# A change to a kernel

A Trainium2 kernel in raw Bass. Each change is traced through the code before it is run; then its result is given, and at the end why.

## The inputs

From the reference program:

~~~python
D_MODEL = 1024
BATCH = 1
SEQ = 512
DEPTH = 1
HG_HEADS = 8
HG_DK = 128
HG_DV = D_MODEL // HG_HEADS
HG_KWIDTH = HG_HEADS * HG_DK
HG_VWIDTH = HG_HEADS * HG_DV
HG_CHUNK = 64
AT_Q_HEADS = 16
AT_KV_HEADS = 4
AT_HEAD_DIM = D_MODEL // AT_Q_HEADS
AT_GROUP = AT_Q_HEADS // AT_KV_HEADS
WINDOW = 128
AT_BLOCK = WINDOW
AT_QWIDTH = AT_Q_HEADS * AT_HEAD_DIM
AT_KVWIDTH = AT_KV_HEADS * AT_HEAD_DIM
N_EXPERTS = 32
TOP_K = 4
D_FF_EXPERT = D_MODEL
SWIGLU_LIMIT = 7.0
SWIGLU_ALPHA = 1.702
MOE_BLOCK = 128
NORM_EPS = 1e-5
IN_SIZES = (HG_KWIDTH, HG_KWIDTH, HG_KWIDTH, HG_VWIDTH, HG_VWIDTH, AT_QWIDTH, AT_KVWIDTH, AT_KVWIDTH, D_MODEL, D_MODEL)
IN_WIDTH = sum(IN_SIZES)
IN_SPLITS = tuple(int(c) for c in np.cumsum(IN_SIZES)[:-1])
kernel_name = 'hybrid_hgrn2_swa_moe_encoder_block'
_drawn_inputs = setup_inputs
def setup_inputs(seed: int = 0) -> dict:
    key = jax.random.key(seed)
    ks = jax.random.split(key, 16)
    f32 = jnp.float32
    def nrm(k, shape, scale):
        return scale * jax.random.normal(k, shape, f32)
    x = jax.random.normal(ks[0], (BATCH, SEQ, D_MODEL), f32)
    norm_mix_gain = 1.0 + nrm(ks[1], (DEPTH, D_MODEL), 0.01)
    w_in = nrm(ks[2], (DEPTH, D_MODEL, IN_WIDTH), D_MODEL ** -0.5)
    hg_lb_fwd = nrm(ks[3], (DEPTH + 1, HG_KWIDTH), 0.1)
    hg_lb_bwd = nrm(ks[4], (DEPTH + 1, HG_KWIDTH), 0.1)
    hg_norm_gain = 1.0 + nrm(ks[5], (DEPTH, HG_DV), 0.01)
    attn_sink = nrm(ks[6], (DEPTH, AT_Q_HEADS), 0.5)
    w_out = nrm(ks[7], (DEPTH, D_MODEL, D_MODEL), D_MODEL ** -0.5)
    norm_ffn_gain = 1.0 + nrm(ks[8], (DEPTH, D_MODEL), 0.01)
    w_router = nrm(ks[9], (DEPTH, D_MODEL, N_EXPERTS), D_MODEL ** -0.5)
    b_router = nrm(ks[10], (DEPTH, N_EXPERTS), 0.01)
    w_up_gate = nrm(ks[11], (DEPTH, N_EXPERTS, D_MODEL, 2 * D_FF_EXPERT), D_MODEL ** -0.5)
    b_up_gate = nrm(ks[12], (DEPTH, N_EXPERTS, 2 * D_FF_EXPERT), 0.01)
    w_down = nrm(ks[13], (DEPTH, N_EXPERTS, D_FF_EXPERT, D_MODEL), D_FF_EXPERT ** -0.5)
    b_down = nrm(ks[14], (DEPTH, N_EXPERTS, D_MODEL), 0.01)
    final_norm_gain = 1.0 + nrm(ks[15], (D_MODEL,), 0.01)
    return {'x': x, 'norm_mix_gain': norm_mix_gain, 'w_in': w_in, 'hg_lb_fwd': hg_lb_fwd,
            'hg_lb_bwd': hg_lb_bwd, 'hg_norm_gain': hg_norm_gain, 'attn_sink': attn_sink,
            'w_out': w_out, 'norm_ffn_gain': norm_ffn_gain, 'w_router': w_router,
            'b_router': b_router, 'w_up_gate': w_up_gate, 'b_up_gate': b_up_gate,
            'w_down': w_down, 'b_down': b_down, 'final_norm_gain': final_norm_gain}
def setup_inputs(seed=0):
    import zlib
    import numpy as np
    out = dict(_drawn_inputs(seed))
    spreads = {}
    factors = {'hg_lb_fwd': 3.345,
     'hg_lb_bwd': 3.364,
     'hg_norm_gain': 2.938,
     'b_up_gate': 8.0,
     'b_down': 8.0,
     'final_norm_gain': 5.719}
    for name, (base, spread) in spreads.items():
        noise = np.random.default_rng([zlib.crc32(name.encode()), seed]).standard_normal(out[name].shape)
        drawn = base * np.exp(spread * noise) if base else spread * noise
        out[name] = __import__('jax').numpy.asarray(drawn.astype(out[name].dtype))
    for name, factor in factors.items():
        out[name] = (out[name] * factor).astype(out[name].dtype)
    return out
~~~

## The kernel

This version passes the check below. Parts that the changes do not touch are left out, as marked.

~~~python
from contextlib import ExitStack
import numpy as np
import concourse.bass as bass
from concourse import mybir
F32, F32R, BF16 = mybir.dt.float32, mybir.dt.float32r, mybir.dt.bfloat16
I32, U32 = mybir.dt.int32, mybir.dt.uint32
ALU, ACT, AX = mybir.AluOpType, mybir.ActivationFunctionType, mybir.AxisListType
P = 128
T, D = 512, 1024
NT, KD = T // P, D // P
NH = 8
CH = 64
NCH = T // CH
QH, KVH, DH = 16, 4, 64
# ... lines 15 to 20 stand in the diff
MAXOVER = T * TOPK // BLK - 1
LIMIT, ALPHA = 7.0, 1.702
# ... lines 23 to 25 left out
C_Q, C_FF, C_FB, C_V, C_G = 0, D, 2 * D, 3 * D, 4 * D
C_AQ = 5 * D
# ... lines 28 to 59 left out
def build(nc, x, norm_mix_gain, w_in, hg_lb_fwd, hg_lb_bwd, hg_norm_gain, attn_sink, w_out,
# ... lines 61 to 69 left out
    def sb(name, shape, dt=F32):
        size = int(np.prod(shape[1:])) * (2 if dt == BF16 else 4)
        t = nc.alloc_sbuf_tensor_at(name, shape, dt, offset=at[0])
        at[0] += -(-size // 32) * 32
        return t
# ... lines 75 to 123 left out
    assert at[0] <= 229368, at[0]
    at[0] = front_work
# ... lines 126 to 137 stand in the diff
    hres = sb("hres", [P, NT, D])
    bias = sb("bias", [3 * NE, 3 * D], BF16)
    tab = sb("tab", [P, NE * NB, 2], I32)
# ... lines 141 to 145 left out
    done = sb("done", [P, 1])
# ... lines 147 to 179 left out
    xTH = sb("xTH", [P, KD, P], F32R)
    xTL = sb("xTL", [P, KD, P], F32R)
    gcl = sb("gcl", [P, FF]); ucl = sb("ucl", [P, FF]); sg = sb("sg", [P, FF]); actv = sb("actv", [P, FF])
    aTH = sb("aTH", [P, KD, P], F32R)
    aTL = sb("aTL", [P, KD, P], F32R)
# ... lines 185 to 194 left out
    bank = [nc_psum[:, i * 512:(i + 1) * 512] for i in range(8)]
    def sem(name):
        return nc.alloc_semaphore(name)
    def sems(name, n):
        return [sem(f"{name}{i}") for i in range(n)]
    ident = cst[:, K_ID:K_TF]
    gain_mix = [vecs[:, R_NG + k:R_NG + k + 1] for k in range(KD)]
    def mm3(ps, lh, ll, rh, rl, start, stop):
        nc.tensor.matmul(ps, lh, rh, start=start, stop=False)
        nc.tensor.matmul(ps, lh, rl, start=False, stop=False)
# ... lines 205 to 211 stand in the diff
    vecT_done, vec_ready, lb_step, lb_exp = sem("vecT_done"), sem("vec_ready"), sem("lb_step"), sem("lb_exp")
    zeroed = sem("zeroed")
    w_hi, w_lo, proj_done = sem("w_hi"), sem("w_lo"), sem("proj_done")
    kd_ready, av_ready = sem("kd_ready"), sem("av_ready")
    th_ready, f_ready, k_ready, ln_ready, cum_ready = sem("th_ready"), sem("f_ready"), sem("k_ready"), sem("ln_ready"), sem("cum_ready")
    q_ready, ec_ready, dc_ready, qk_ready = sem("q_ready"), sem("ec_ready"), sem("dc_ready"), sem("qk_ready")
    kT_done, kt_ready, sc_done, sc_ready = sem("kT_done"), sem("kt_ready"), sem("sc_done"), sem("sc_ready")
    U_done, st_ready, o_done = sem("U_done"), sem("st_ready"), sem("o_done")
    tht_ready, v_ready, ts_free, G1_step, G1_ready, vab_ready = sem("tht_ready"), sem("v_ready"), sem("ts_free"), sem("G1_step"), sem("G1_ready"), sem("vab_ready")
    osq_ready, oms_step, osd_ready, ors_ready, og_ready, mg_ready = sem("osq_ready"), sem("oms_step"), sem("osd_ready"), sem("ors_ready"), sem("og_ready"), sem("mg_ready")
    aq_ready, kcur_ready, vcur_ready = sem("aq_ready"), sem("kcur_ready"), sem("vcur_ready")
    s_done, s_ready, mx_ready, nm_ready, p_ready = sem("s_done"), sem("s_ready"), sem("mx_ready"), sem("nm_ready"), sem("p_ready")
    pT_done, pT_ready, att_done = sem("pT_done"), sem("pT_ready"), sem("att_done")
    se_ready, l_step, att_step, ma_ready = sem("se_ready"), sem("l_step"), sem("att_step"), sem("ma_ready")
    mT_done, mh_done, ml_done = sem("mT_done"), sem("mh_done"), sem("ml_done")
    wo_done, h_in, h_ready = sem("wo_done"), sem("h_in"), sem("h_ready")
    sq1, ms1, sd1, rs1, xr_ready, x2_out = sem("sq1"), sem("ms1"), sem("sd1"), sem("rs1"), sem("xr_ready"), sems("x2_out", 2)
    b_in, b_step = sem("b_in"), sem("b_step")
# ... lines 230 to 237 stand in the diff
    g_ready, ucl_ready, sg_ready, t_ready, act_ready = sem("g_ready"), sem("ucl_ready"), sem("sg_ready"), sem("t_ready"), sem("act_ready")
    aT_done, aTh_ready, aTl_ready = sem("aT_done"), sem("aTh_ready"), sem("aTl_ready")
    y_ready, y_out, experts_done = sem("y_ready"), sem("y_out"), sem("experts_done")
    yk_in, acc_step, sq2, ms2, sd2, rs2, fin_ready, out_done = sems("yk_in", 2), sem("acc_step"), sem("sq2"), sem("ms2"), sem("sd2"), sem("rs2"), sem("fin_ready"), sems("out_done", 2)
    nsink_ready, pay_ready, ixs_ready = sem("nsink_ready"), sem("pay_ready"), sem("ixs_ready")
    fg_in, ng_in = sem("fg_in"), sem("ng_in")
# ... lines 244 to 251 left out
    def at_head(fn, eng, first=True):
        fn(0, True, False)
# ... lines 254 to 268 stand in the diff
            eng.wait_ge(over_out, 16)
        n = eng.value_load(regs_in[0:1, 0:1], min_val=0, max_val=MAXOVER)
        with eng.If(n > 0):
            with eng.Fori(0, MAXOVER) as j:
                with eng.If(n > j):
                    if needs_code:
                        code = eng.value_load(over_list[bass.ds(j, 1), 0:1], min_val=0, max_val=NE * NB - 1)
# ... lines 276 to 280 left out
    with nc.Block() as block:
        @block.sync
        def _(sp):
# ... lines 284 to 292 left out
            def load_block(slot, col, free):
                src = w_in_t[:, :, bass.ds(col, P)] if not isinstance(col, int) else w_in_t[:, :, col:col + P]
# ... lines 295 to 297 left out
                sp.dma_start(fraw[:, slot, :, :], src).then_inc(fraw_in[slot], 16)
# ... lines 299 to 302 left out
            with sp.Fori(1, NH) as h:
                for b in range(8):
                    col = sp.snap(h * P + block_cols[b])
                    load_block(b % 4, col, sp.to_reg(8 * h + (PRE_B + b - 3)))
# ... lines 307 to 330 stand in the diff
            for r in range(3):
                sp.dma_start(braw[r * NE:(r + 1) * NE, 0:2 * FF], b_up_gate[0]).then_inc(b_in, 16)
# ... lines 333 to 342 stand in the diff
            sp.wait_ge(rT_done, NT * 2)
            sp.dma_start(wr[:, :, :], w_router[0].rearrange("(k p) n -> p k n", p=P)).then_inc(wr_in, 16)
            sp.dma_start(brb[:, :], b_router.to_broadcast([P, NE])).then_inc(wr_in, 16)
            sp.wait_ge(fill_ready, 1)
            sp.dma_start(slots.rearrange("(p c) t -> p (c t)", p=P), fill[:, :]).then_inc(fill_out, 16)
            sp.wait_ge(slot_out, 16 * NT * TOPK)
# ... lines 349 to 378 stand in the diff
                if j >= 2:
# ... lines 380 to 391 left out
        def _(pe):
# ... lines 393 to 396 left out
            for k in range(KD):
                for j in range(NT):
                    if k == 0:
                        pe.wait_ge(xn0, j + 1)
                    last = nc.tensor.transpose(bank[k][:, j * P:(j + 1) * P], xt[:, j, k * P:(k + 1) * P], ident)
                last.then_inc(xt_done, 1)
            def project_cols(g, slot, split, ready, bank_sem, bank_n):
# ... lines 404 to 406 left out
                for k in range(KD):
                    last = mm3(bank[g % 2], wsH[:, slot, k, :], wsL[:, slot, k, :], xnH[:, k, :], xnL[:, k, :],
                               k == 0, k == KD - 1)
                last.then_inc(proj_done, 1)
            def project_tokens(g, j, nblk, ready, bank_sem, bank_n):
# ... lines 412 to 415 left out
                for k in range(KD):
                    last = mm3(ps, xnH[:, k, tok], xnL[:, k, tok], tsH[:, k, 0:nblk, :], tsL[:, k, 0:nblk, :],
# ... lines 418 to 426 left out
            def updates(h):
                pe.wait_ge(vab_ready, 2 * h + 2)
                for d, (kt, U) in enumerate(((ktF, U4), (ktB, U6))):
# ... lines 430 to 436 left out
                    for j in range(NT):
                        last = nc.tensor.matmul(U[:, 2 * j:2 * j + 2, :], kt[:, j, :], vab[:, j, :, :],
# ... lines 439 to 469 left out
            def attend(h, us):
                for u in us:
# ... lines 472 to 479 left out
                    for i in range(len(tiles)):
                        last = nc.tensor.transpose(bank[2 + a][:, i * P:(i + 1) * P], sbuf_p[:, a, i * P:(i + 1) * P], ident)
                    last.then_inc(pT_done, 1)
                for u in us:
# ... lines 484 to 490 left out
                    for i, t in enumerate(tiles):
                        last = nc.tensor.matmul(bank[7][:, n * P + a * DH:n * P + (a + 1) * DH], pTs[:, a, i, :],
                                                vcur[:, t, :], start=i == 0, stop=i == len(tiles) - 1)
                    last.then_inc(att_done, 1)
            def keys_and_chunk_scores(h, d):
# ... lines 496 to 501 left out
                for j in range(NT):
                    last = nc.tensor.transpose(bank[2][:, j * P:(j + 1) * P], ki[:, j * P:(j + 1) * P], ident)
# ... lines 504 to 506 left out
                for j in range(NT):
                    tok = slice(j * P, (j + 1) * P)
                    last = nc.tensor.matmul(bank[3][:, tok], ki[:, tok], qd[:, tok], start=True, stop=True)
# ... lines 510 to 535 left out
                keys_and_chunk_scores(h, 1)
# ... lines 537 to 542 stand in the diff
                    pe.wait_ge(ml_done, k - 5)
                elif k == 0:
                    pe.wait_ge(mg_ready, NH)
                for j in range(NT):
                    last = nc.tensor.transpose(bank[b_][:, j * P:(j + 1) * P], merged[:, j, k * P:(k + 1) * P], ident)
# ... lines 548 to 562 stand in the diff
                    b_ = 2 * (j % 2) + half
# ... lines 564 to 567 left out
                    for k in range(4 * half, 4 * half + 4):
                        last = nc.tensor.transpose(bank[b_][:, (k % 4) * P:(k % 4 + 1) * P], xr[:, j % 2, k * P:(k + 1) * P], ident)
                    last.then_inc(rT_done, 1)
            pe.wait_ge(rT_ready, 2 * NT)
            pe.wait_ge(wr_in, 32)
            for j in range(NT):
                for k in range(KD):
                    last = nc.tensor.matmul(bank[4][:, j * NE:(j + 1) * NE], rT[:, k, j * P:(j + 1) * P], wr[:, k, :],
# ... lines 576 to 578 left out
            for j in range(NT + 1):
                tiles = list(range(min(j, NT)))
                ps = bank[5][:, j * NE:(j + 1) * NE]
                for n_, t in enumerate(tiles):
                    last = nc.tensor.matmul(ps, cst[:, K_ON:K_ON + P], msk[:, t, :], start=n_ == 0,
                                            stop=j == NT and n_ == NT - 1)
                if j < NT:
                    last = nc.tensor.matmul(ps, cst[:, K_LT:K_LT + P], msk[:, j, :], start=not tiles, stop=True)
            last.then_inc(pos_done, 1)
            def x_part(i):
                pe.wait_ge(xg_in, 16 * i + 16)
                if first(i):
                    pe.wait_ge(xg_zero, 1)
                for b_ in range(2):
# ... lines 593 to 599 stand in the diff
                if first(i):
                    pe.wait_ge(b_step, BIAS_STEPS)
                for n in range(4):
# ... lines 603 to 613 stand in the diff
                for b_ in range(2):
# ... lines 615 to 621 stand in the diff
                for n in range(2):
# ... lines 623 to 636 stand in the diff
            a_part(0, 4)
            with pe.Fori(1, NE - 1) as i:
                up_part(i)
                pe.wait_ge(aTl_ready, 2 * i)
                x_part(i + 1)
                down_part(i - 1)
                a_part(i, 2 * i + 4)
            up_part(NE - 1)
            down_part(NE - 2)
            a_part(NE - 1, 2 * NE)
            down_part(NE - 1)
# ... lines 648 to 656 stand in the diff
            A = nc.scalar.activation
            for j in range(NT):
# ... lines 659 to 661 left out
                A(junk[:, :], xt[:, j, :], ACT.Square, accum_out=stat[:, j:j + 1]).then_inc(sq0, 1)
            for j in range(NT):
                act.wait_ge(ms0, j + 1)
                A(stat[:, 8 + j:9 + j], stat[:, 4 + j:5 + j], ACT.Sqrt).then_inc(sd0, 1)
# ... lines 666 to 735 left out
            def head(h, is_first, is_last):
# ... lines 737 to 789 left out
                A(att[:, 32:40], att[:, 24:32], ACT.Exp).then_inc(se_ready, 1)
# ... lines 791 to 793 left out
                evac_kT(h, 1)
# ... lines 795 to 820 stand in the diff
                    act.wait_ge(x2_out[j % 2], 16)
                    act.wait_ge(rT_done, 2 * (j - 2) + 2)
                A(xr[:, j % 2, :], hres[:, j, :], ACT.Square, accum_out=stat[:, 16 + j:17 + j]).then_inc(sq1, 1)
                act.wait_ge(ms1, j + 1)
                A(stat[:, 24 + j:25 + j], stat[:, 20 + j:21 + j], ACT.Sqrt).then_inc(sd1, 1)
            for j in range(NT):
                for half in range(2):
                    n = 2 * j + half
                    act.wait_ge(rT_done, n + 1)
                    A(rT[:, 4 * half:4 * half + 4, j * P:(j + 1) * P],
                      bank[2 * (j % 2) + half].rearrange("p (k t) -> p k t", k=4), ACT.Copy).then_inc(rT_ready, 1)
# ... lines 832 to 897 stand in the diff
                if j >= 2:
                    act.wait_ge(out_done[j % 2], 16)
                A(fin[:, j % 2, :], acc[:, j % 2, :], ACT.Square, accum_out=stat[:, 32 + j:33 + j]).then_inc(sq2, 1)
                act.wait_ge(ms2, j + 1)
                A(stat[:, 40 + j:41 + j], stat[:, 36 + j:37 + j], ACT.Sqrt).then_inc(sd2, 1)
        @block.vector
        def _(dve):
# ... lines 905 to 959 left out
            def states(h, d):
                U, S, dc = ((nc_psum[:, 4 * 512:6 * 512], SF, dcF), (nc_psum[:, 6 * 512:8 * 512], SB, dcB))[d]
                U = U.rearrange("p (n v) -> p n v", n=NCH)
# ... lines 963 to 1118 left out
            at_head(head, dve)
            states(NH - 1, 0)
# ... lines 1121 to 1142 stand in the diff
                    V.tensor_tensor(hs, hs, bank[2 * j + n], ALU.add).then_inc(h_ready, 1)
            for j in range(NT):
                dve.wait_ge(sq1, j + 1)
                V.tensor_scalar(stat[:, 20 + j:21 + j], stat[:, 16 + j:17 + j], 1.0 / D, EPS, ALU.mult, ALU.add).then_inc(ms1, 1)
# ... lines 1147 to 1207 left out
            def x_low(i):
                for b_ in range(2):
                    dve.wait_ge(xTh_ready, 2 * i + b_ + 1)
                    V.tensor_tensor(xTL[:, 4 * b_:4 * b_ + 4, :], bank[6 + b_].rearrange("p (k s) -> p k s", k=4),
                                    xTH[:, 4 * b_:4 * b_ + 4, :].bitcast(F32), ALU.subtract).then_inc(xTl_ready, 1)
            def a_low(i):
                for b_ in range(2):
# ... lines 1215 to 1222 stand in the diff
                V.tensor_scalar(ucl[:, :], hu[:, FF:2 * FF], LIMIT, -LIMIT, ALU.min, ALU.max).then_inc(ucl_ready, 1)
            def swiglu(i):
# ... lines 1225 to 1229 left out
                dve.wait_ge(sg_ready, i + 1)
                if not first(i):
# ... lines 1232 to 1274 stand in the diff
                    dve.wait_ge(fin_ready, j - 1)
                dve.wait_ge(yk_in[j % 2], 64 * (j // 2 + 1))
# ... lines 1277 to 1290 left out
        def _(gp):
            G = nc.gpsimd
# ... lines 1293 to 1297 left out
            for kv in range(KVH):
                src, dst = (slice(0, DH), slice(DH, P)) if kv % 2 == 0 else (slice(DH, P), slice(0, DH))
# ... lines 1300 to 1311 left out
            def kv_of(h):
# ... lines 1313 to 1315 left out
                src = kdup[:, kv, :] if isinstance(h, int) else kdup[:, bass.ds(kv, 1), :].rearrange("p o t -> p (o t)")
# ... lines 1317 to 1320 left out
            def head(h, is_first, is_last):
# ... lines 1322 to 1331 left out
                G.tensor_copy(vab[0:CH, :, 0, :], vv[0:CH, :, :]).then_inc(vab_ready, 1)
                gp.wait_ge(zeroed, 3)
                gp.wait_ge(vab_ready, 2 * h + 1)
                G.tensor_copy(vab[CH:P, :, 1, :], vv[CH:P, :, :]).then_inc(vab_ready, 1)
# ... lines 1336 to 1338 left out
            gp.wait_ge(zeroed, 3)
# ... lines 1340 to 1345 stand in the diff
                ins.then_inc(b_step, 1)
                step[0] += 1
                gp.wait_ge(b_step, step[0])
            for part in range(3):
                own = slice(part * NE, (part + 1) * NE)
                chain(G.tensor_copy(bias[own, :], braw[own, :]))
                for later in range(part + 1, 3):
                    own2 = slice(later * NE, (later + 1) * NE)
# ... lines 1354 to 1359 stand in the diff
                pv = pay[:, :, :].rearrange("p (j k) c -> p j k c", k=TOPK)
                G.iota(pv[:, :, k, 0], pattern=[[P, NT]], base=0, channel_multiplier=1).then_inc(pay_ready, 1)
                G.iota(pv[:, :, k, 1], pattern=[[P, NT]], base=k * T, channel_multiplier=1).then_inc(pay_ready, 1)
# ... lines 1363 to 1377 left out
            def gather(i, code):
                if not first(i):
                    gp.wait_ge(xT_done, 2 * i)
                src = tab[:, code, :] if isinstance(code, int) else tab[:, bass.ds(code, 1), :].rearrange("p o c -> p (o c)")
                G.tensor_copy(ixg[:, :], src).then_inc(ix_ready, 1)
                n = i + 1 if isinstance(i, int) else gp.to_reg(i + 1)
                gp.wait_ge(x2_out[0], 32)
                gp.wait_ge(ix_ready, n)
                gp.indirect_dma_start(xg[:, :], None, x2d, bass.IndirectOffsetOnAxis(ap=ixg[:, 0:1], axis=0),
                                      bounds_check=last_token, oob_is_err=False).then_inc(xg_in, 16)
            def scatter(i, code):
# ... lines 1389 to 1423 stand in the diff
        'norm_ffn_gain', 'w_router', 'b_router', 'w_up_gate', 'b_up_gate', 'w_down', 'b_down', 'final_norm_gain']
# ... lines 1425 to 1437 left out
~~~

## The check

Each version is built for the chip and then run in the instruction-level simulator with its race detector on. The run must end, and the outputs must be finite and agree with the reference within bounds. A version can fail by a data race, a semaphore race, a deadlock, NaN or inf, wrong values, a read of memory that it has not written, or a refusal by the build. The simulator fills memory that was never written with NaN and refuses most reads of bytes that still belong to an earlier tile.

## Change 1, to the kernel above

~~~diff
--- before.py
+++ after.py
@@ -15,6 +15,8 @@
 WIN = 128
 NE, TOPK, FF = 32, 4, 1024
 RS_MAX = 1 + NT + NT + 2
+RAW, SPLIT = 6, 4
+BODY = 12
 BIAS_STEPS = 9
 BLK = 128
 NB = T // BLK
@@ -126,12 +128,9 @@
     xt = sb("xt", [P, NT, D])
     junk = sb("junk", [P, D])
     at[0] = small_top
-    uraw = sb("uraw", [P, 4, 2 * FF])
-    draw = sb("draw", [P, 2, 2, D])
-    uH = sb("uH", [P, 2, 2 * FF], F32R)
-    uL = sb("uL", [P, 2, 2 * FF], F32R)
-    dH = sb("dH", [P, 2, 2, D], F32R)
-    dL = sb("dL", [P, 2, 2, D], F32R)
+    wraw = sb("wraw", [P, RAW, 2 * FF])
+    wH = sb("wH", [P, SPLIT, 2 * FF], F32R)
+    wL = sb("wL", [P, SPLIT, 2 * FF], F32R)
     moe_w_top = at[0]
     at[0] = max(moe_w_top, front_w_top)
     at[0] = max(at[0], front_work)
@@ -205,7 +204,7 @@
         return nc.tensor.matmul(ps, ll, rh, start=False, stop=stop)
     cst_in, vec_in, bc_in = sem("cst_in"), sem("vec_in"), sem("bc_in")
     x_in = sems("x_in", NT)
-    fraw_in, uraw_in, draw_in = sems("fraw_in", 4), sems("uraw_in", 4), sems("draw_in", 2)
+    fraw_in, wraw_in = sems("fraw_in", 4), sems("wraw_in", RAW)
     kdup_in = sem("kdup_in")
     sq0, ms0, sd0, rs0, xn0 = sem("sq0"), sem("ms0"), sem("sd0"), sem("rs0"), sem("xn0")
     xt_done, xh_done, xl_done = sem("xt_done"), sem("xh_done"), sem("xl_done")
@@ -230,8 +229,7 @@
     rT_done, rT_ready, wr_in, lg_done, r_step, rexp_ready = sem("rT_done"), sem("rT_ready"), sem("wr_in"), sem("lg_done"), sem("r_step"), sem("rexp_ready")
     mask_ready, pos_done, row_ready, fill_ready, fill_out, slot_out = sem("mask_ready"), sem("pos_done"), sem("row_ready"), sem("fill_ready"), sem("fill_out"), sem("slot_out")
     tab_in, over_ready, over_out = sem("tab_in"), sem("over_ready"), sem("over_out")
-    u_hi, u_lo, u_lop, u_used = sem("u_hi"), sem("u_lo"), sem("u_lop"), sem("u_used")
-    d_hi, d_lo, d_used = sem("d_hi"), sem("d_lo"), sem("d_used")
+    p_hi, p_lo, p_lop, p_used = sem("p_hi"), sem("p_lo"), sem("p_lop"), sem("p_used")
     sel_in = sems("sel_in", 2)
     ix_ready, xg_in, xg_zero = sem("ix_ready"), sem("xg_in"), sem("xg_zero")
     xT_done, xTh_ready, xTl_ready = sem("xT_done"), sem("xTh_ready"), sem("xTl_ready")
@@ -254,15 +252,30 @@
         with eng.Fori(1, NH - 1) as h:
             fn(h, False, False)
         fn(NH - 1, False, True)
-    POOL_P = (2, 5)
-    VEC_P = tuple(p for p in range(8) if p not in POOL_P)
+    POOL_B = (1, 5, 9)
+    VEC_B = tuple(b for b in range(BODY) if b not in POOL_B)
     def first(i):
         return isinstance(i, int) and i == 0
-    def wait_u_split(eng, i, p):
-        if p in POOL_P:
-            eng.wait_ge(u_lop, len(POOL_P) * i + (POOL_P.index(p) + 1))
+    def wait_split(eng, k, b):
+        if b in POOL_B:
+            eng.wait_ge(p_lop, len(POOL_B) * k + (POOL_B.index(b) + 1))
         else:
-            eng.wait_ge(u_lo, len(VEC_P) * i + (VEC_P.index(p) + 1))
+            eng.wait_ge(p_lo, len(VEC_B) * k + (VEC_B.index(b) + 1))
+    def high(act, k, b):
+        act.wait_ge(wraw_in[b % RAW], 16 * BODY // RAW * k + 16 * (b // RAW + 1))
+        if not (first(k) and b < SPLIT):
+            act.wait_ge(p_used, BODY * k + (b + 1 - SPLIT))
+        nc.scalar.activation(wH[:, b % SPLIT, :], wraw[:, b % RAW, :], ACT.Copy).then_inc(p_hi, 1)
+    def low_part(eng, engine, k, b, done):
+        eng.wait_ge(p_hi, BODY * k + (b + 1))
+        engine.tensor_tensor(wL[:, b % SPLIT, :], wraw[:, b % RAW, :], wH[:, b % SPLIT, :].bitcast(F32),
+                             ALU.subtract).then_inc(done, 1)
+    def up_at(i, over=False):
+        return (i, 4) if over or first(i) else (i, 0)
+    def down_at(i, over=False):
+        return (i + 1, 0) if over or (isinstance(i, int) and i == NE - 1) else (i + 1, 8)
+    def used(at_, n):
+        return BODY * at_[0] + (at_[1] + n)
     def run_overflow(eng, item, needs_code=False):
         eng.wait_ge(over_ready, 1)
         if needs_code:
@@ -307,24 +320,21 @@
             sp.wait_ge(w_lo, PRE_B + 8 * NH)
             sp.wait_ge(proj_done, PRE_G + 8 * NH)
             d_src0 = w_out.rearrange("(q k p) n -> q p k n", p=P, k=2)
-            def load_d(slot, src, free):
-                if free is not None:
-                    sp.wait_ge(d_lo, free)
-                sp.dma_start(draw[:, slot, :, :], src).then_inc(draw_in[slot], 16)
-            def load_u(p, src, i):
-                if p >= 4:
-                    wait_u_split(sp, i, p - 4)
-                elif not first(i):
-                    wait_u_split(sp, i - 1, p + 4)
-                sp.dma_start(uraw[:, p % 4, :], src).then_inc(uraw_in[p % 4], 16)
+            def load_piece(k, b, src):
+                if b >= RAW:
+                    wait_split(sp, k, b - RAW)
+                elif not first(k):
+                    wait_split(sp, k - 1, b + BODY - RAW)
+                sp.dma_start(wraw[:, b % RAW, :] if len(src.shape) == 2 else
+                             wraw[:, b % RAW, :].rearrange("p (k n) -> p k n", k=2), src).then_inc(wraw_in[b % RAW], 16)
             def up_src(e, p):
                 return w_up_gate[0][bass.ds(e, 1), p * P:(p + 1) * P, :].rearrange("o p n -> (o p) n")
             def down_src(e, q):
                 return w_down[0][bass.ds(e, 1), q * 2 * P:(q + 1) * 2 * P, :].rearrange("o (k p) n -> p (o k) n", p=P)
-            load_d(0, d_src0[0], None)
-            load_d(1, d_src0[1], None)
-            for p in range(4):
-                load_u(p, up_src(0, p), 0)
+            for q in range(4):
+                load_piece(0, q, d_src0[q])
+            for p in range(2):
+                load_piece(0, 4 + p, up_src(0, p))
             sp.wait_ge(mg_ready, NH)
             for j in range(NT):
                 sp.dma_start(hres[:, j, :], x[0, j * P:(j + 1) * P, :]).then_inc(h_in, 16)
@@ -333,10 +343,8 @@
                 sp.dma_start(braw[r * NE:(r + 1) * NE, 2 * FF:], b_down[0]).then_inc(b_in, 16)
             sp.dma_start(fgain[:, :], final_norm_gain.rearrange("(a n) -> a n", a=1).to_broadcast([P, D])).then_inc(fg_in, 16)
             sp.dma_start(ngain[:, :], norm_ffn_gain.to_broadcast([P, D])).then_inc(ng_in, 16)
-            load_d(0, d_src0[2], 1)
-            load_d(1, d_src0[3], 2)
-            for p in range(4, 6):
-                load_u(p, up_src(0, p), 0)
+            for p in range(2, 6):
+                load_piece(0, 4 + p, up_src(0, p))
             for j in range(NT):
                 sp.wait_ge(xr_ready, j + 1)
                 sp.dma_start(x2d[j * P:(j + 1) * P, :], xr[:, j % 2, :]).then_inc(x2_out[j % 2], 16)
@@ -349,30 +357,35 @@
             sp.dma_start(tab[:, :, :], slots.rearrange("(p c) t -> p c t", p=P)).then_inc(tab_in, 16)
             sp.wait_ge(over_ready, 1)
             sp.dma_start(over_list[:, :], ovi[:, 0:1]).then_inc(over_out, 16)
-            def load_sel(s, e, used, n):
+            def load_sel(s, e, used):
                 row = selectors[bass.ds(e, 1), :, :].rearrange("o p n -> (o p) n")
-                if n is not None:
-                    sp.wait_ge(used, n)
+                if used is not None:
+                    sp.wait_ge(p_used, used)
                 sp.dma_start(sel[:, s, :].bitcast(mybir.dt.uint16), row).then_inc(sel_in[s], 16)
-            def load_down(i, e):
-                load_sel(1, e, d_used, None if first(i) else 4 * i + 1)
+            def load_body(e, is_first):
+                load_sel(0, e, 5 if is_first else BODY * e - (BODY - 1))
+                for p in range(8):
+                    load_piece(e, p, up_src(e, p))
+                load_sel(1, e - 1, None if is_first else BODY * e - 3)
                 for q in range(4):
-                    load_d(q % 2, down_src(e, q), 4 * i + (4 + q - 1))
-            def load_up(i, e):
-                load_sel(0, e, u_used, None if first(i) else 8 * i - 7)
-                for p in range(8):
-                    load_u(p, up_src(e, p), i)
-            load_sel(0, 0, None, None)
+                    load_piece(e, 8 + q, down_src(e - 1, q))
+            load_sel(0, 0, None)
             for p in range(6, 8):
-                load_u(p, up_src(0, p), 0)
-            with sp.Fori(1, NE) as e:
-                load_up(e, e)
-                load_down(e - 1, e - 1)
-            load_down(NE - 1, NE - 1)
+                load_piece(0, 4 + p, up_src(0, p))
+            load_body(1, True)
+            with sp.Fori(2, NE) as e:
+                load_body(e, False)
+            load_sel(1, NE - 1, BODY * NE - 3)
+            for q in range(4):
+                load_piece(NE, q, down_src(NE - 1, q))
             def overflow(i, code):
                 e = nc.s_assert_within(code >> 2, 0, NE - 1, skip_runtime_bounds_check_because="codes are below NE * NB")
-                load_up(i, e)
-                load_down(i, e)
+                load_sel(0, e, BODY * i - 7)
+                for p in range(8):
+                    load_piece(i, 4 + p, up_src(e, p))
+                load_sel(1, e, BODY * i + 1)
+                for q in range(4):
+                    load_piece(i + 1, q, down_src(e, q))
             run_overflow(sp, overflow, needs_code=True)
             sp.wait_ge(experts_done, 1)
             for j in range(NT):
@@ -537,6 +550,8 @@
             at_head(head, pe)
             updates(NH - 1)
             output(NH - 1)
+            def half_piece(kk, n):
+                return slice(kk * D + n * 512, kk * D + (n + 1) * 512)
             for k in range(KD):
                 b_ = k % 6
                 if k >= 6:
@@ -548,15 +563,15 @@
                 last.then_inc(mT_done, 1)
             pe.wait_ge(ml_done, KD)
             for q in range(4):
-                pe.wait_ge(d_lo, q + 1)
+                wait_split(pe, 0, q)
                 for kk in range(2):
                     k = 2 * q + kk
                     for j in range(NT):
                         for n in range(2):
                             last = mm3(bank[2 * j + n], mTH[:, k, j * P:(j + 1) * P], mTL[:, k, j * P:(j + 1) * P],
-                                       dH[:, q % 2, kk, n * 512:(n + 1) * 512], dL[:, q % 2, kk, n * 512:(n + 1) * 512],
+                                       wH[:, q, half_piece(kk, n)], wL[:, q, half_piece(kk, n)],
                                        k == 0, k == KD - 1)
-                last.then_inc(d_used, 1)
+                last.then_inc(p_used, 1)
             for j in range(NT):
                 pe.wait_ge(xr_ready, j + 1)
                 for half in range(2):
@@ -593,7 +608,8 @@
                     for k in range(4 * b_, 4 * b_ + 4):
                         last = nc.tensor.transpose(bank[6 + b_][:, (k % 4) * P:(k % 4 + 1) * P], xg[:, k * P:(k + 1) * P], ident)
                     last.then_inc(xT_done, 1)
-            def up_part(i):
+            def up_part(i, over=False):
+                k, b0 = up_at(i, over)
                 if not first(i):
                     pe.wait_ge(ucl_ready, i)
                 pe.wait_ge(sel_in[0], 16 * i + 16)
@@ -603,11 +619,12 @@
                     nc.tensor.matmul(bank[n], sel[:, 0, :], bias[:, n * 512:(n + 1) * 512], start=True, stop=False)
                 pe.wait_ge(xTl_ready, 2 * i + 2)
                 for p in range(8):
-                    wait_u_split(pe, i, p)
+                    wait_split(pe, k, b0 + p)
+                    slot = (b0 + p) % SPLIT
                     for n in range(4):
                         cols = slice(n * 512, (n + 1) * 512)
-                        last = mm3(bank[n], xTH[:, p, :], xTL[:, p, :], uH[:, p % 2, cols], uL[:, p % 2, cols], False, p == 7)
-                    last.then_inc(u_used, 1)
+                        last = mm3(bank[n], xTH[:, p, :], xTL[:, p, :], wH[:, slot, cols], wL[:, slot, cols], False, p == 7)
+                    last.then_inc(p_used, 1)
             def a_part(i, x_before):
                 pe.wait_ge(act_ready, i + 1)
                 pe.wait_ge(xTl_ready, x_before)
@@ -615,7 +632,8 @@
                     for k in range(4 * b_, 4 * b_ + 4):
                         last = nc.tensor.transpose(bank[6 + b_][:, (k % 4) * P:(k % 4 + 1) * P], actv[:, k * P:(k + 1) * P], ident)
                     last.then_inc(aT_done, 1)
-            def down_part(i):
+            def down_part(i, over=False):
+                k, b0 = down_at(i, over)
                 if not first(i):
                     pe.wait_ge(y_ready, i)
                 pe.wait_ge(sel_in[1], 16 * i + 16)
@@ -623,14 +641,13 @@
                     nc.tensor.matmul(bank[4 + n], sel[:, 1, :], bias[:, (4 + n) * 512:(5 + n) * 512], start=True, stop=False)
                 pe.wait_ge(aTl_ready, 2 * i + 2)
                 for q in range(4):
-                    pe.wait_ge(d_lo, 4 * i + (4 + q + 1))
+                    wait_split(pe, k, b0 + q)
+                    slot = (b0 + q) % SPLIT
                     for kk in range(2):
-                        k = 2 * q + kk
                         for n in range(2):
-                            cols = slice(n * 512, (n + 1) * 512)
-                            last = mm3(bank[4 + n], aTH[:, k, :], aTL[:, k, :], dH[:, q % 2, kk, cols], dL[:, q % 2, kk, cols],
-                                       False, k == KD - 1)
-                    last.then_inc(d_used, 1)
+                            last = mm3(bank[4 + n], aTH[:, 2 * q + kk, :], aTL[:, 2 * q + kk, :], wH[:, slot, half_piece(kk, n)],
+                                       wL[:, slot, half_piece(kk, n)], False, 2 * q + kk == KD - 1)
+                    last.then_inc(p_used, 1)
             x_part(0)
             up_part(0)
             x_part(1)
@@ -648,9 +665,9 @@
             def overflow(i):
                 pe.wait_ge(aTl_ready, 2 * i)
                 x_part(i)
-                up_part(i)
+                up_part(i, True)
                 a_part(i, 2 * i + 2)
-                down_part(i)
+                down_part(i, True)
             run_overflow(pe, overflow)
         @block.scalar
         def _(act):
@@ -795,26 +812,13 @@
             at_head(head, act)
             norm_square(NH - 1)
             norm_sqrt(NH - 1)
+            for q in range(4):
+                high(act, 0, q)
             for k in range(KD):
                 act.wait_ge(mT_done, k + 1)
                 A(mTH[:, k, :], bank[k % 6], ACT.Copy).then_inc(mh_done, 1)
-            act.wait_ge(mT_done, KD)
-            for q in range(4):
-                act.wait_ge(draw_in[q % 2], 16 * (q // 2) + 16)
-                if q >= 2:
-                    act.wait_ge(d_used, q - 1)
-                A(dH[:, q % 2, :, :], draw[:, q % 2, :, :], ACT.Copy).then_inc(d_hi, 1)
-            def split_u(i, p):
-                act.wait_ge(uraw_in[p % 4], 32 * i + 16 * (p // 4 + 1))
-                if not (first(i) and p < 2):
-                    act.wait_ge(u_used, 8 * i + (p - 1))
-                A(uH[:, p % 2, :], uraw[:, p % 4, :], ACT.Copy).then_inc(u_hi, 1)
-            def split_d(i, q):
-                act.wait_ge(draw_in[q % 2], 32 * i + 16 * (q // 2 + 3))
-                act.wait_ge(d_used, 4 * i + (4 + q - 1))
-                A(dH[:, q % 2, :, :], draw[:, q % 2, :, :], ACT.Copy).then_inc(d_hi, 1)
-            split_u(0, 0)
-            split_u(0, 1)
+            for p in range(3):
+                high(act, 0, 4 + p)
             for j in range(NT):
                 act.wait_ge(h_ready, 2 * j + 2)
                 if j >= 2:
@@ -832,66 +836,63 @@
             act.wait_ge(r_step, RS_MAX)
             for j in range(NT):
                 A(gst[:, j, 0:4], v8[:, j, 0:4], ACT.Exp, bias=gst[:, j, 4:5], accum_out=gst[:, j, 5:6]).then_inc(rexp_ready, 1)
-            def x_high(i):
+            def x_high(i, last_up):
                 for b_ in range(2):
                     act.wait_ge(xT_done, 2 * i + b_ + 1)
-                    if b_ == 0 and not first(i):
-                        act.wait_ge(u_used, 8 * i)
+                    if b_ == 0 and last_up is not None:
+                        act.wait_ge(p_used, last_up)
                     A(xTH[:, 4 * b_:4 * b_ + 4, :], bank[6 + b_].rearrange("p (k s) -> p k s", k=4), ACT.Copy).then_inc(xTh_ready, 1)
-            def a_high(i):
+            def a_high(i, last_down):
                 for b_ in range(2):
                     act.wait_ge(aT_done, 2 * i + b_ + 1)
-                    if b_ == 0 and not first(i):
-                        act.wait_ge(d_used, 4 * i + 4)
+                    if b_ == 0 and last_down is not None:
+                        act.wait_ge(p_used, last_down)
                     A(aTH[:, 4 * b_:4 * b_ + 4, :], bank[6 + b_].rearrange("p (k s) -> p k s", k=4), ACT.Copy).then_inc(aTh_ready, 1)
             def sigmoid(i):
                 act.wait_ge(g_ready, i + 1)
                 if not first(i):
                     act.wait_ge(act_ready, i)
                 A(sg[:, :], gcl[:, :], ACT.Sigmoid, scale=ALPHA).then_inc(sg_ready, 1)
-            def y_evac(i):
-                act.wait_ge(d_used, 4 * i + 8)
+            def y_evac(i, over=False):
+                act.wait_ge(p_used, used(down_at(i, over), 4))
                 if not first(i):
                     act.wait_ge(y_out, 16 * i)
                 A(ysb[:, :], ybank, ACT.Copy).then_inc(y_ready, 1)
-            x_high(0)
-            for p in range(2, 8):
-                split_u(0, p)
-            x_high(1)
+            x_high(0, None)
+            for p in range(3, 8):
+                high(act, 0, 4 + p)
+            high(act, 1, 0)
+            x_high(1, used(up_at(0), 8))
             sigmoid(0)
-            split_u(1, 0)
-            split_u(1, 1)
-            a_high(0)
-            def main(i, prefetch):
-                for p in range(2, 8):
-                    split_u(i, p)
-                split_d(i - 1, 0)
-                split_d(i - 1, 1)
+            high(act, 1, 1)
+            high(act, 1, 2)
+            a_high(0, None)
+            def body(i, prefetch):
+                for b in range(3, 11):
+                    high(act, i, b)
+                high(act, i, 11)
                 if prefetch:
-                    x_high(i + 1)
+                    x_high(i + 1, used((i, 0), 8))
                 sigmoid(i)
-                split_d(i - 1, 2)
-                split_d(i - 1, 3)
-                if prefetch:
-                    split_u(i + 1, 0)
-                    split_u(i + 1, 1)
+                for b in range(3 if prefetch else 1):
+                    high(act, i + 1, b)
                 y_evac(i - 1)
-                a_high(i)
+                a_high(i, used((i, 8), 4))
             with act.Fori(1, NE - 1) as i:
-                main(i, True)
-            main(NE - 1, False)
-            for q in range(4):
-                split_d(NE - 1, q)
+                body(i, True)
+            body(NE - 1, False)
+            for q in range(1, 4):
+                high(act, NE, q)
             y_evac(NE - 1)
             def overflow(i):
-                x_high(i)
+                x_high(i, used((i, 0), 0))
                 for p in range(8):
-                    split_u(i, p)
+                    high(act, i, 4 + p)
                 sigmoid(i)
-                a_high(i)
+                a_high(i, used((i, 0), 4))
                 for q in range(4):
-                    split_d(i, q)
-                y_evac(i)
+                    high(act, i + 1, q)
+                y_evac(i, True)
             run_overflow(act, overflow)
             for j in range(NT):
                 act.wait_ge(acc_step, 4 * j + 4)
@@ -1121,22 +1122,19 @@
             states(NH - 1, 1)
             norm_stats(NH - 1)
             gated_output(NH - 1)
+            def low_piece(k, b):
+                low_part(dve, V, k, b, p_lo)
+            low_piece(0, 0)
+            dve.wait_ge(mT_done, KD)
+            low_piece(0, 2)
             for k in range(KD):
                 dve.wait_ge(mh_done, k + 1)
                 V.tensor_tensor(mTL[:, k, :], bank[k % 6], mTH[:, k, :].bitcast(F32), ALU.subtract).then_inc(ml_done, 1)
-            for q in range(4):
-                dve.wait_ge(d_hi, q + 1)
-                V.tensor_tensor(dL[:, q % 2, :, :], draw[:, q % 2, :, :], dH[:, q % 2, :, :].bitcast(F32), ALU.subtract).then_inc(d_lo, 1)
-            def low_u(i, p):
-                dve.wait_ge(u_hi, 8 * i + (p + 1))
-                V.tensor_tensor(uL[:, p % 2, :], uraw[:, p % 4, :], uH[:, p % 2, :].bitcast(F32), ALU.subtract).then_inc(u_lo, 1)
-            def low_d(i, q):
-                dve.wait_ge(d_hi, 4 * i + (4 + q + 1))
-                V.tensor_tensor(dL[:, q % 2, :, :], draw[:, q % 2, :, :], dH[:, q % 2, :, :].bitcast(F32), ALU.subtract).then_inc(d_lo, 1)
-            low_u(0, 0)
-            low_u(0, 1)
+            low_piece(0, 3)
+            for b in (4, 6):
+                low_piece(0, b)
             dve.wait_ge(h_in, 16 * NT)
-            dve.wait_ge(d_used, 4)
+            dve.wait_ge(p_used, 4)
             for j in range(NT):
                 for n in range(2):
                     hs = hres[:, j, n * 512:(n + 1) * 512]
@@ -1215,8 +1213,8 @@
                     dve.wait_ge(aTh_ready, 2 * i + b_ + 1)
                     V.tensor_tensor(aTL[:, 4 * b_:4 * b_ + 4, :], bank[6 + b_].rearrange("p (k s) -> p k s", k=4),
                                     aTH[:, 4 * b_:4 * b_ + 4, :].bitcast(F32), ALU.subtract).then_inc(aTl_ready, 1)
-            def clamp(i):
-                dve.wait_ge(u_used, 8 * i + 8)
+            def clamp(i, over=False):
+                dve.wait_ge(p_used, used(up_at(i, over), 8))
                 if not first(i):
                     dve.wait_ge(act_ready, i)
                 V.tensor_scalar(gcl[:, :], hu[:, 0:FF], LIMIT, None, ALU.min).then_inc(g_ready, 1)
@@ -1232,43 +1230,40 @@
                     dve.wait_ge(aT_done, 2 * i)
                 V.tensor_tensor(actv[:, :], ucl[:, :], sg[:, :], ALU.mult).then_inc(act_ready, 1)
             x_low(0)
-            for p in VEC_P[2:]:
-                low_u(0, p)
+            for b in (7, 8, 10, 11):
+                low_piece(0, b)
+            low_piece(1, 0)
             clamp(0)
             x_low(1)
             swiglu(0)
-            low_u(1, 0)
-            low_u(1, 1)
+            low_piece(1, 2)
             a_low(0)
-            def main(i, prefetch):
-                for p in VEC_P[2:]:
-                    low_u(i, p)
-                low_d(i - 1, 0)
-                low_d(i - 1, 1)
+            def body(i, prefetch):
+                for b in (3, 4, 6, 7, 8, 10):
+                    low_piece(i, b)
                 clamp(i)
+                low_piece(i, 11)
                 if prefetch:
                     x_low(i + 1)
                 swiglu(i)
-                low_d(i - 1, 2)
-                low_d(i - 1, 3)
+                low_piece(i + 1, 0)
                 if prefetch:
-                    low_u(i + 1, 0)
-                    low_u(i + 1, 1)
+                    low_piece(i + 1, 2)
                 a_low(i)
             with dve.Fori(1, NE - 1) as i:
-                main(i, True)
-            main(NE - 1, False)
-            for q in range(4):
-                low_d(NE - 1, q)
+                body(i, True)
+            body(NE - 1, False)
+            for q in (2, 3):
+                low_piece(NE, q)
             def overflow(i):
                 x_low(i)
-                for p in VEC_P:
-                    low_u(i, p)
-                clamp(i)
+                for b in (4, 6, 7, 8, 10, 11):
+                    low_piece(i, b)
+                clamp(i, True)
                 swiglu(i)
                 a_low(i)
-                for q in range(4):
-                    low_d(i, q)
+                for q in (0, 2, 3):
+                    low_piece(i + 1, q)
             run_overflow(dve, overflow)
             for j in range(NT):
                 if j >= 2:
@@ -1340,6 +1335,9 @@
             gp.wait_ge(lb_step, 10)
             kv_of(0)
             at_head(head, gp)
+            def low_piece(k, b):
+                low_part(gp, G, k, b, p_lop)
+            low_piece(0, 1)
             gp.wait_ge(b_in, 16 * 6)
             step = [0]
             def chain(ins):
@@ -1354,6 +1352,7 @@
                     chain(G.tensor_copy(bias[own2, :], braw[own2, :]))
                     chain(G.tensor_tensor(braw[own2, :], braw[own2, :], bias[own2, :], ALU.subtract))
             assert step[0] == BIAS_STEPS
+            low_piece(0, 5)
             gp.wait_ge(rT_done, 2 * NT)
             G.memset(fill[:, :], NONE).then_inc(fill_ready, 1)
             for k in range(TOPK):
@@ -1389,35 +1388,41 @@
                 src = tab[:, code, :] if isinstance(code, int) else tab[:, bass.ds(code, 1), :].rearrange("p o c -> p (o c)")
                 gp.wait_ge(tab_in, 16)
                 gp.wait_ge(y_ready, i + 1)
+                if not first(i):
+                    gp.wait_ge(y_out, 16 * i)
                 G.tensor_copy(ixs[:, :], src).then_inc(ixs_ready, 1)
                 gp.wait_ge(tab_in, 16)
                 gp.wait_ge(ixs_ready, i + 1)
                 gp.indirect_dma_start(yd, bass.IndirectOffsetOnAxis(ap=ixs[:, 1:2], axis=0), ysb[:, :], None,
                                       bounds_check=last_assignment, oob_is_err=False).then_inc(y_out, 16)
-                gp.wait_ge(y_out, 16 * i + 16)
-            def low_u(i, p):
-                gp.wait_ge(u_hi, 8 * i + (p + 1))
-                G.tensor_tensor(uL[:, p % 2, :], uraw[:, p % 4, :], uH[:, p % 2, :].bitcast(F32), ALU.subtract).then_inc(u_lop, 1)
             gather(0, 0)
-            for p in POOL_P:
-                low_u(0, p)
+            low_piece(0, 9)
             gather(1, NB)
-            def main(i, prefetch):
-                for p in POOL_P:
-                    low_u(i, p)
+            def body(i, prefetch, is_second):
+                low_piece(i, 1)
                 if prefetch:
                     gather(i + 1, NB * (i + 1))
-                scatter(i - 1, NB * (i - 1))
-            with gp.Fori(1, NE - 1) as i:
-                main(i, True)
-            main(NE - 1, False)
+                if not is_second:
+                    scatter(i - 2, NB * (i - 2))
+                low_piece(i, 5)
+                low_piece(i, 9)
+            body(1, True, True)
+            body(2, True, False)
+            with gp.Fori(3, NE - 1) as i:
+                body(i, True, False)
+            body(NE - 1, False, False)
+            low_piece(NE, 1)
+            scatter(NE - 2, NB * (NE - 2))
             scatter(NE - 1, NB * (NE - 1))
+            gp.wait_ge(y_out, 16 * NE)
             def overflow(i, code):
                 code = gp.snap(code)
                 gather(i, code)
-                for p in POOL_P:
-                    low_u(i, p)
+                low_piece(i, 5)
+                low_piece(i, 9)
+                low_piece(i + 1, 1)
                 scatter(i, code)
+                gp.wait_ge(y_out, 16 * i + 16)
             run_overflow(gp, overflow, needs_code=True)
             G.memset(done[:, :], 0.0).then_inc(experts_done, 1)
 _INS = ['x', 'norm_mix_gain', 'w_in', 'hg_lb_fwd', 'hg_lb_bwd', 'hg_norm_gain', 'attn_sink', 'w_out',
~~~

### Trace

1. Hunks in order.
- Constants `RAW, SPLIT = 6, 4` and `BODY = 12`.
- SBUF: `uraw`, `draw`, `uH`, `uL`, `dH`, `dL` become `wraw` (6 slots), `wH` and `wL` (4 slots).
- Semaphores: `wraw_in` x6, `p_hi`, `p_lo`, `p_lop`, `p_used`.
- Helpers `wait_split`, `high`, `low_part`, `up_at`, `down_at`, `used`.
- sync: `load_piece`, `load_body`, `load_sel`.
- tensor: w_out, `up_part`, `down_part` use unified piece indices.
- scalar: order of `high`, with waits through `used`.
- vector: `low_piece` order. gpsimd: `low_piece` for b 1, 5, 9, scatter delayed by one body, and the `y_out` wait moved.

2. Space. Old bytes per partition: uraw 4*8192=32768, draw 2*2*4096=16384, uH and uL 16384 each, dH and dL 16384 each; total 114688. New: wraw 49152, wH 32768, wL 32768; total 114688. The sum is equal, so the layout after `moe_w_top` is unchanged. Early loads land in the overlay `small_top` upward. The region overlaps front buffers such as `xt` and `junk` only if the left-out offsets say so; the old code loaded all six slots (draw 0,1 and uraw 0..3, the first 49152 bytes) at the same point. New wraw is exactly those first 49152 bytes. The upper 65536 bytes hold split outputs, as before.

3. Who writes the split area early? Old: the first `dH` write came after `act.wait_ge(mT_done, KD)`. New: `high(act, 0, q)` for q 0..3 runs before any `mT_done` wait, and the wait was dropped. Does wH lie over front buffers still in use by the tensor engine? wH spans bytes 49152..81920 from `small_top`, wL 81920..114688. Vector: `low_piece(0, 0)` precedes `dve.wait_ge(mT_done, KD)`, while `low_piece(0, 2)` follows it, and Pool's `low_piece(0, 1)` has no such wait. So the placement is deliberate: wL slot 2 overlaps something that lives until `mT_done`, most plausibly `merged`, and slots 0 and 1 do not. The front layout is left out (lines 75 to 123), so which buffer lies under wH slots 0..3 and wL 0, 1 cannot be read.

4. What is ordered before ACT's `high(0, q)`? It waits `wraw_in[q]`, whose load follows `sp.wait_ge(w_lo, PRE_B + 8 * NH)` and `proj_done`. Thus projections are complete and the weight staging, `xnH`, `xnL` are dead. ACT has passed its own head(7), `norm_sqrt`. Buffers that remain alive are head-7 working tiles and `merged`. Old uH lay at 49152..65536, uL 65536..81920, dH 81920..98304, dL 98304..114688: old dH and dL were written only after `mT_done`, which covers everything. The new early writes at 49152..98304 (wH and wL 0, 1) rest on unseen lines. wL slot 1 ends at 98304, slot 2 begins there. The line `dve.wait_ge(mT_done, KD)` placed exactly between slots 0 and 2 suggests the author computed the overlay.

5. Raw-slot counts. Pieces b of body k use slot b%6, two per body per slot. `high` waits 32k + 16*(b//6+1): k=0,b=0: 16; b=6: 32; k=1,b=0: 48. Loader for (k,b): b>=6 waits split of b-6, else of (k-1, b+6). Residues: POOL_B {1,5,9}; slot 1: b=1 pool, b=7 vector; slot 3: b=3 vec, b=9 pool; each wait names the right engine. Since p_lo is incremented in vector order, the piece order must be ascending: body order 3,4,6,7,8,10,11, then next 0,2. VEC_B = 0,2,3,4,6,7,8,10,11, nine entries: matches. Pool order 1,5,9: matches. The low piece waits `p_hi`, so high's read of wraw is also finished.

6. Order of `p_hi`: ACT must issue b in order. Body 0: 0..3, then 4,5,6, then 7..11 (`range(3, 8)` gives 4+3..4+7). Then (1,0), (1,1), (1,2), then body 3..10, 11, next 0..2. At NE-1: 3..11, then (32,0), then 1..3. Overflow i>=32: (32,4)..(32,11), (33,0)..(33,3). Total per overflow item is 12. Consistent.

7. `p_used` order on tensor: w_out 4, up(0) 8 = 12. Body 1: up(1) b 0..7, down(0) b 8..11. Tensor loop: `up_part(i)`, `x_part(i+1)`, `down_part(i-1)`: agrees. Tail: up(31), down(30), then down(31) at (32,0..3). `high` waits for 12k+b+1-4 used: piece four earlier is consumed, so slot b%4 of wH and wL is free (12 divisible by 4). wL: the low piece waits p_hi, transitively after p_used. Good. Split slot w_out: q 0..3 are slots 0..3; up b0=4 slot 0. Good.

8. Selector loads. `load_sel(0, e, 5 for e=1)`: sel slot 0 is read by up(0)'s first matmuls; p_used>=5 means up(0) piece 0 is done, in-order on tensor, so the selector matmuls are done. e=2: 24-11=13: up(1) first piece done is 13. Good. `load_sel(1, e-1)`: for e=2, 21: down(0) at (1,8), first done is 12+9=21. Good. `load_sel(1, NE-1, 12*32-3=381)`: down(30) at (31,8): 372+9=381. Good. Overflow i=32: up(31) first piece is 372+1=373; expression 384-7=377, greater than needed and reached (up ends 380). Overflow i=33: up(32) at (32,4): 384+5=389; 396-7=389. sel 1: 12*32+1=385: down(31) first. Good.

9. Deadlock by interleaving, body 0. sp loads pieces 0..5, then waits `mg_ready`, hres, bias; then pieces (0,6..9): needs split 0..3. b=6 waits low 0, b=7 waits low 1 on Pool. Pool does `low_piece(0,1)` before `b_in`. b_in DMAs precede those. Piece (0,9) waits low 3. Vector: low 0, mT, low 2, mTL loop, low 3. Fine. Loads (0,10),(0,11) come after `tab_in`: piece 10 waits low 4, 11 waits Pool low 5 (after bias chain). High 4,5,6 need p_used 1..3 from w_out matmuls, which need split 0..2; w_out q=3 needs low 3, before 4. Vector low 4 waits high 4, needs p_used 1, which is PE q=0, needing ml_done: done earlier. low 6 waits p_hi 7, p_used>=3. Good. ACT `high(0,6)` needs wraw 6 loaded: after low 0, fine, with the sp loads preceding not needing ACT. Pool low 5 before `rT_done` wait, p_hi 6: good.

10. ACT then high 7 needs p_used 4; high 8 needs p_used 5: up(0) piece 0, needing low 4 (done) and xTl, sel, b_step. Vector low 7 after `x_low(0)`. up(0) piece 1 is low 5 on Pool; piece 5 (b=9) Pool after gather(0). Then `high(1,0)` needs p_used 9, loads (1,0) waits low 6. Sp: `load_sel(0,1,5)` then pieces. (1,0) before x_high(1) and clamp(0); clamp waits p_used 12. Vector `low_piece(1,0)` before clamp: high(1,0) used 9 obtained from low 8. Good. PE: up(0), x_part(1), a_part. x_part(1) needs Pool gather(1), after low 9, and bank 6,7 freed. `high(1,1)` needs used 10, after sigmoid, which waits g_ready from clamp(0). Fine. Pool low(1,1) follows gather(1), which waits xT_done 2.

11. Middle body i=5. ACT highs 3..10, 11: high(5,11) needs 60+8=68 used, i.e. up(5) fully done; up(5) needs only lows 0..7. Highs 8..10 need used 5..7. Vector low 3,4,6,7,8,10 then clamp (used 68), then low 11. low 10 needs high 10: used 67. No cycle. PE: after up(5) waits `aTl_ready 10`, x_part(6), down(4) needs y_ready 4 and lows 8..11. Pool low 9 comes after low(5,1), gather(6), scatter(3), low 5. Gather(6) waits xT_done 12, i.e. x_part(5)'s end: earlier body. Scatter(3) waits y_ready 4: y_evac(3) is in ACT body 4, needing down(3), in PE body 4. But low 5 of body 5 is behind it, needed by up(5) later than down(3): no cycle. y_evac(3) waits y_out 48: scatter(2), in Pool body 4. Fine. ACT next highs (6,0..2) need used 69..71: down(4) pieces, lows 8..10, where vector low 10 is earlier. Vector low(6,0) needs used 69. y_evac(4) needs 72: low 11, after clamp(5). Then a_high waits 72. Pool's low(6,1) after low(5,9). PE down(4) needs sel 1: sp loads p 0..7, then sel 1, fine.

12. Does sp stall? Piece (5,6) waits low(5,0), (5,11) waits Pool low(5,5), all earlier. (6,0) waits low(5,6). Sel 0 for e=6 waits 61. Fine. Scatter's `y_out` wait for 16*i before the `ixs` rewrite keeps the old DMA's index read finished. y_evac(i) waits y_out 16i, so ysb is safe.

13. Tail. Body 31: no prefetch; ACT high(32,0) needs used 381; vector low(32,0); y_evac(30) needs 384: down(30). a_high(31), then highs 1..3 need used 382..384. Vector a_low then lows 2,3; Pool low(32,1) before scatter(30), which waits y_out 480 from scatter(29): Pool body 31. Then down(31) requires y_ready 31: y_evac(30) waits y_out 480. Good. y_evac(31) waits used 12*32+4=388 and y_out 496.

14. Overflow: x_high(32) waits 384+0 — should it protect xTH from up(31), ended at 380? Met. `i=33`: 396 = 12*33: up(32) ends at 384+12=396. a_high(32) waits 388: down(31). Clamp over: (32,4)+8=396. y_evac over: (33,0)+4=400. sp loads (33,0..3) wait lows (32,6..9). Correct. Pool's order 5, 9, then (33,1), matches. Overflow scatter(32) waits y_out 512, reached.

15. x_high(i+1) in body: used((i,0),8)=up(i) done; x_high(1): used (0,4)+8=12. `a_high(i)` waits down(i-1) = (i,8)+4. Good. The PE's `wait_split` covers both H and L since low follows high on `p_hi`. Semaphores with two incrementers: each has one engine. Clamp reads banks 0..3 after all up; down's half_piece slices kk*1024+n*512: 0, 512, 1024, 1536, matching the `(k n)` layout; DMA's source shape has 3 dims for `d_src0[q]` and `down_src`. `wraw[:, slot, :].rearrange("p (k n) -> p k n", k=2)` is legal.

16. The vector hres wait is `p_used >= 4`: w_out all done, and bank ranges stay safe. Pool's `tensor_tensor` writes F32R wL as the old `uL`. `low_part` operands are all SBUF from partition 0. BODY//RAW: `16 * BODY // RAW * k` = 32*k, left to right (192//6=32). Good.

17. Weighing. Every count closes. The riskiest new access is ACT's `high(act, 0, q)` writing wH before `mT_done`, with wL slots 0 and 1; it rests on the overlay in lines left out, though `dve.wait_ge(mT_done, KD)` before slot 2 points to a computed boundary. Forecast: it passes, with a data race against a front buffer as the alternative.

Verdict before the run: it passes the check (chance of passing: 72 in 100).

### Result

The version deadlocked.

~~~text
DeadlockException: Deadlock detected!
simulate(): machine quiescent with 33 timeline(s) still parked — deadlock:
  core 0 I-2042: parked on SemWait { wait: SyncWait { sync_type: semaphore, id: 181, ant_name: Some("ml_done"), wait_mode: sem_ge_imm, wait_value: Some(1), wait_reg: None }, receive_overhead_ns: 29 }
  core 0 I-308: parked on SemWait { wait: SyncWait { sync_type: semaphore, id: 210, ant_name: Some("p_lo"), wait_mode: sem_ge_imm, wait_value: Some(2), wait_reg: None }, receive_overhead_ns: 0 }
  core 0 I-3699: parked on SemWait { wait: SyncWait { sync_type: semaphore, id: 179, ant_name: Some("mT_done"), wait_mode: sem_ge_imm, wait_value: Some(7), wait_reg: None }, receive_overhead_ns: 8 }
[cut]
~~~

## Trying a fix

The message, cut after three of 33 timelines, shows part of a ring. `ml_done` 1 is the tensor engine's wait at k = 6 (`k - 5`); `mT_done` 7 is ACT's wait for that same block; `p_lo` 2 is sync's wait for piece 2 before loading piece 8. Transposes 0 to 5 are issued, so `mT_done` stops at 6. The vector engine sits at the added `dve.wait_ge(mT_done, KD)`, which needs 8, ahead of the loop whose subtractions raise `ml_done`. Step 9 wrongly called that order fine. The repair can let that loop run first, while piece 2 stays behind all eight transposes. Moving the wait and `low_piece(0, 2)` below the loop does both; dropping the wait could expose a front buffer likely lying under the slot. No other printed wait repeats the slip.

~~~diff
--- before.py
+++ after.py
@@ -1126,9 +1126,9 @@
                 low_part(dve, V, k, b, p_lo)
             low_piece(0, 0)
-            dve.wait_ge(mT_done, KD)
-            low_piece(0, 2)
             for k in range(KD):
                 dve.wait_ge(mh_done, k + 1)
                 V.tensor_tensor(mTL[:, k, :], bank[k % 6], mTH[:, k, :].bitcast(F32), ALU.subtract).then_inc(ml_done, 1)
+            dve.wait_ge(mT_done, KD)
+            low_piece(0, 2)
             low_piece(0, 3)
             for b in (4, 6):
~~~

`ml_done` now rises as soon as ACT has copied a block, so transposes 6 and 7 can issue and `mT_done` reaches 8. Vector pieces keep the order 0, 2, 3, so no count or space total moves. Output-projection matmuls wait for `ml_done` 8 before piece 0, so they do not need piece 2 sooner. The remaining risk is a hidden race of the early high or low writes with an unseen front buffer, or a later deadlock; passing is likelier. Chance of passing: 80 in 100.

The patched version passed the check.

The pass confirms the ring and the move that breaks it, a cure; the patched version was not run on a chip. Of the ring, the printed lines show only the tensor engine's wait; the vector engine's is not among them and is read from the code, and ACT and sync are held up by the ring without being part of it. The moved wait now adds nothing, since `mh_done` 8 already follows all eight transposes, so it could go too. Only with `low_piece(0, 2)` above the loop could dropping it expose a buffer, and the buffer under that slot was a guess at left-out lines. Given up is piece 2's subtraction ahead of the loop.

## Why change 1 failed

An engine's wait holds back everything that follows it on that engine, so it may not ask for a count whose producer needs an increment from behind it. Before the change the vector engine entered the `mTL` loop with no such wait, and ACT's `act.wait_ge(mT_done, KD)` stood after its own copy loop. A chip would hang too: the Trainium skill's hang page lists unsatisfiable waits as a cause.

The trace in hindsight. Step 9 went wrong. It walked the vector engine as "low 0, mT, low 2, mTL loop, low 3. Fine." and then took `ml_done` as "done earlier", without asking what a full `mT_done` itself requires. The printed tensor loop has `b_ = k % 6`: six banks serve eight groups of transposes, so the last two groups wait for the vector engine to drain a bank. One trip at `k` = 6 would have shown it.

Step 3 saw the same new line and called the placement deliberate, reading it only as evidence about memory overlap. Step 4 repeated that use, and step 17 cited it in support of the pass. Step 17's "Every count closes" was thus false, and its alternative, a race on a front buffer, is not what the run reported.

To carry over. When a change puts a wait ahead of work that frees buffers, check whether the count it asks for can be reached without that work: here eight groups of transposes share six banks, so a count of six can be reached before the loop and a count of eight cannot.
